# A change to a kernel

A Trainium2 kernel in raw Bass. Each change is traced through the code before it is run; then its result is given, and at the end why.

## The inputs

From the reference program:

~~~python
D_MODEL = 1024
BATCH = 1
SEQ = 256
DEPTH = 1
DEC_BATCH = 8
DEC_SEQ = 1
PAST_LEN = 2048
PAGE_SIZE = 128
D_CONV = D_MODEL
CONV_W = 3
D_SSM = D_MODEL
SSM_H = 16
SSM_GROUPS = D_SSM // SSM_H
STATE_N = 64
DT_MIN = 0.001
DT_MAX = 0.1
N_EXPERTS = 64
TOP_K = 8
N_ROUTE_GROUPS = 8
TOPK_GROUPS = 4
D_EXPERT = 256
D_SHARED = 256
ROUTED_SCALE = 2.5
LN_EPS = 1e-5
ALPHA = (2.0 * DEPTH) ** 0.25
BETA = (8.0 * DEPTH) ** -0.25
D_IN = 3 * D_CONV + D_SSM + 2 * D_MODEL
kernel_name = "hybrid_shortconv_s5_moe_decode_step"
F32 = jnp.float32
~~~

The reference program's inputs, by name, type and shape:

~~~text
x_prompt: float32 [1, 256, 1024]
x_sample: float32 [8, 1, 1024]
state_conv: float32 [1, 8, 2, 1024]
state_ssm_re: float32 [1, 8, 64, 64]
state_ssm_im: float32 [1, 8, 64, 64]
w_in: float32 [1, 1024, 6144]
b_in: float32 [1, 6144]
conv_w: float32 [1, 3, 1024]
w_conv_out: float32 [1, 1024, 1024]
a_re: float32 [1, 64, 64]
a_im: float32 [1, 64, 64]
log_dt: float32 [1, 64]
ssm_b_re: float32 [1, 64, 64, 16]
ssm_b_im: float32 [1, 64, 64, 16]
ssm_c_re: float32 [1, 64, 16, 64]
ssm_c_im: float32 [1, 64, 16, 64]
ssm_d: float32 [1, 1024]
w_glu: float32 [1, 1024, 1024]
b_glu: float32 [1, 1024]
w_ssm_out: float32 [1, 1024, 1024]
w_o: float32 [1, 1024, 1024]
ln1_g: float32 [1, 1024]
ln1_b: float32 [1, 1024]
w_router: float32 [1, 1024, 64]
router_bias: float32 [1, 64]
w_gate: float32 [1, 64, 1024, 256]
w_up: float32 [1, 64, 1024, 256]
w_down: float32 [1, 64, 256, 1024]
ws_gate: float32 [1, 1024, 256]
ws_up: float32 [1, 1024, 256]
ws_down: float32 [1, 256, 1024]
ln2_g: float32 [1, 1024]
ln2_b: float32 [1, 1024]
~~~

## The kernel

This version passes the check below. Parts that the changes do not touch are left out, as marked.

~~~python
from contextlib import ExitStack
import numpy as np
import concourse.bass as bass
from concourse import mybir
ALU = mybir.AluOpType
ACT = mybir.ActivationFunctionType
AX = mybir.AxisListType
F32 = mybir.dt.float32
I32 = mybir.dt.int32
BF16 = mybir.dt.bfloat16
P = 128
D = 1024
KC = D // P
LP = 256
NS = 8
T = LP + NS
G, H, N = 64, 16, 64
NT = G * N // P
PB = P // 32
SEG = 64
NSEG = LP // SEG
SS = NS // NSEG
ROW = SEG + SS
HC = KC // 2
E = 64
F = 256
FC = F // P
TOPK, RG, TOPG = 8, 8, 4
# ... lines 29 to 32 left out
TC = 3
US, CG, XC, BG, GA, GB, CONV, GLU, SSM, OUT = (i * KC for i in range(10))
STRIPS = 10 * KC
RING = 4
UNIT = 2
# ... lines 38 to 45 left out
V_LN = V_D + KC
# ... lines 47 to 50 left out
NV = V_RB + E
# ... lines 52 to 56 left out
class Steps:
    def __init__(self, eng, sem):
        self.eng, self.sem, self.n = eng, sem, 0
    def did(self, ins):
        ins.then_inc(self.sem, 1)
        self.n += 1
        return self.n
    def settle(self):
        self.eng.wait_ge(self.sem, self.n)
def build(nc, x_t, w_front, vecs, b_sm, c_sm, h0, conv_state, w_router, w_gu, w_dn,
          o_y, o_conv_p, o_conv_s, o_ssm_p, o_ssm_s):
    with ExitStack() as ctx:
        def sb(name, shape, dt=F32):
            return ctx.enter_context(nc.sbuf_tensor(name, shape, dt))
        def sem(name):
            return ctx.enter_context(nc.semaphore(name))
        def carve(flat, *shapes):
            at, out = 0, []
            for shape in shapes:
                n = int(np.prod(shape))
                names = "abcd"[:len(shape)]
                v = flat[:, at:at + n].rearrange(f"p ({' '.join(names)}) -> p {' '.join(names)}", **{m: k for m, k in zip(names, shape)})
                out.append(v)
                at += n
            assert at <= flat.shape[1], (at, flat.shape)
            return out
        SL = 64
        SLOTS = 4
        PAIRS = E // 2
        BIG = float(1 << 20)
        GU_BANK = 0
        SUM_BANKS = (1, 4, 5)
        MEAN_BANK, SQUARE_BANK = (4, 7), (7, 0)
        SHARED_BANKS = (7, 4, 2, 3)
        vec = sb("vec", [P, NV])
        ident = sb("ident", [P, P])
        ones = sb("ones", [P, P])
        tri = sb("tri", [P, P])
# ... lines 95 to 101 stand in the diff
        cgb = sb("cgb", [P, KC, T])
        xcb = sb("xcb", [P, KC, T])
        bgb = sb("bgb", [P, KC, T])
        ring = sb("ring", [P, RING, KC, P])
        low = sb("low", [P, 6 * D])
        high = sb("high", [P, 2 * NT * T + 4096 + 2 * NT * SEG + NT * ROW + 2 * NT * 32 + 2 * NT * NS])
        b_in_sm, bb, bT = carve(low[:], (2, NT, 32), (2, NT, 32), (2, KC, P))
        c_re_neg = low[:, 5 * D:6 * D].rearrange("p (t h) -> p t h", h=32)
        gab, gbb = carve(low[:], (KC, T), (KC, T))
        xt, prod, cosT, sinT, decay, cS, h0s = carve(
# ... lines 112 to 127 stand in the diff
        r_, x1, sq = xcb[:], cgb[:], us[:]
        acc = xcb[:]
        tok = [P, P, NS]
        x_dram = nc.dram_tensor("x_rows_dram", [T, D], F32, kind="Internal").ap()
        tokid = small[:, 0:TC]
        router_bias = sml[0:E, 23, 0:1]
        psum = ctx.enter_context(nc.psum_tensor("banks", [P, 8, 512], F32))
        Y_BANK = (4, 7)
        s_vec, s_x, s_b, s_c, s_h0, s_cst = (sem(n) for n in ("vec_loaded", "x_loaded", "b_loaded", "c_loaded", "h0_loaded", "cst_loaded"))
        slot_loaded = [sem(f"slot{i}_loaded") for i in range(RING)]
        strips_done = sem("strips_done")
# ... lines 139 to 168 left out
        stat_out = sem("stat_out")
# ... lines 170 to 184 left out
        rows_stored = sem("rows_stored")
        picks_ready = sem("picks_ready")
        counted = sem("counted")
        lists_ready = sem("lists_ready")
        iotas_ready = sem("iotas_ready")
        gathers_cleared = sem("gathers_cleared")
        shared_gu = sem("shared_gu")
        shared_silu = sem("shared_silu")
# ... lines 193 to 200 stand in the diff
        selected = sem("selected")
        idx_ready = sem("idx_ready")
        gathered = [sem(f"gathered{i}") for i in range(2)]
        turned = sem("turned")
        xg_ready = sem("xg_ready")
        gu_done = sem("gu_done")
        silu_done = sem("silu_done")
        hx_ready = sem("hx_ready")
        dn_done = sem("dn_done")
        gain_ready = sem("gain_ready")
        first_term = sem("first_term_ready")
        rest_ready = sem("rest_ready")
        second_term = sem("second_term_ready")
        y_split = sem("y_split")
        rows_moved = sem("rows_moved")
        h_turned = sem("h_turned")
        hT_ready = sem("hT_ready")
        numbers_ready = sem("token_numbers_ready")
        sw_ready = sem("sw_ready")
        combined = sem("combined")
        added = sem("added")
# ... lines 222 to 228 left out
            return prod[:, k % 2, i].rearrange("p (g t s) -> p g t s", t=UNIT, s=SEG)
        def with_sine(c, u, r):
            return prod[:, c % 2, 2 * u + r].rearrange("p (g t s) -> p g t s", t=UNIT, s=SEG)
        def prompt_part(r, k):
            return xt[:, r, :, UNIT * k:UNIT * k + UNIT, 0:SEG]
# ... lines 234 to 242 stand in the diff
                sp.dma_start(xT[:], x_t).then_inc(s_x, 16)
                sp.dma_start(ring[:, 0], w_front[0]).then_inc(slot_loaded[0], 16)
                sp.dma_start(b_in_sm, b_sm).then_inc(s_b, 16)
                for n in range(1, RING):
                    sp.dma_start(ring[:, n], w_front[n]).then_inc(slot_loaded[n], 16)
# ... lines 248 to 254 stand in the diff
                    if n == CONV + RING:
                        sp.wait_ge(u_ready, 1)
                        sp.dma_start(o_conv_p, cgb[:, :, LP - 2:LP]).then_inc(conv_stored, 16)
                        sp.dma_start(o_conv_s[:, :, 0], cst[:, :, 1]).then_inc(conv_stored, 16)
                        sp.dma_start(o_conv_s[:, :, 1], cgb[:, :, LP:T]).then_inc(conv_stored, 16)
                    if n == GLU + 2:
                        sp.wait_ge(fin_ready, 4)
                        sp.dma_start(o_ssm_p, sml[:, 18:20]).then_inc(ssm_stored, 16)
                        sp.dma_start(o_ssm_s, h0s).then_inc(ssm_stored, 16)
                        sp.wait_ge(y_ready_ssm, KC)
                        sp.dma_start(wr, w_router).then_inc(router_loaded, 16)
# ... lines 266 to 295 stand in the diff
                sp.wait_ge(conv_stored, 16 * 3)
                sp.wait_ge(ssm_stored, 16 * 2)
                sp.wait_ge(stored, 16 * (KC // 2))
            @block.gpsimd
            def _(pool):
                st = Steps(pool, pool_own)
                st.did(pool.memset(ones[:], 1.0))
                st.settle()
                pool.affine_select(out=ident[:], in_=ones[:], pattern=[[-1, P]], compare_op=ALU.is_equal,
# ... lines 305 to 309 left out
                for k in range(UNITS):
                    pool.wait_ge(demod_done, k + 1)
                    pool.tensor_tensor(prompt_part(0, k), half_prod(k, 0), half_prod(k, 1), ALU.add)
                    pool.tensor_tensor(prompt_part(1, k), half_prod(k, 2), half_prod(k, 3), ALU.subtract).then_inc(xt_made, 1)
# ... lines 314 to 320 left out
                for k in range(KC):
                    pool.tensor_scalar(wr_g[:, k], wr[:, k], vec[:, V_LN + k:V_LN + k + 1], None, ALU.mult).then_inc(gained, 1)
                pool.wait_ge(strips_done, STRIPS)
                pool.affine_select(out=before, in_=ones[:, 0:RG * RG].rearrange("p (g h) -> p g h", g=RG), pattern=[[1, RG], [-1, RG]],
                                   compare_op=ALU.is_gt, fill=0.0, base=0, channel_multiplier=0).then_inc(before_ready, 1)
                pool.memset(x_rows, 0.0).then_inc(gathers_cleared, 1)
                for b in range(2):
# ... lines 328 to 334 stand in the diff
                last_x = pool.to_reg(T - 1)
                def gather(u):
                    pool.sem_inc(rows_moved, 1)
                    pool.indirect_dma_start(x_rows[:, u], None, x_dram, bass.IndirectOffsetOnAxis(ap=idx[:, u:u + 1], axis=0),
                                            bounds_check=last_x, oob_is_err=False).then_inc(gathered[u], 16)
# ... lines 340 to 352 stand in the diff
                act.activation(sml[:, 8:10], sml[:, 8:10], ACT.Sin).then_inc(sines_ready, 1)
                act.wait_ge(s_vec, 16)
                def projected(n, out, func):
                    act.wait_ge(strips_done, n + 1)
                    act.activation(out[:, n % KC], psum[:, 5 + n % 2, 0:T], func,
                                   bias=vec[:, V_BIN + n:V_BIN + n + 1]).then_inc(bank_free[n % 2], 1)
                for n in range(US, TURN_AT):
                    projected(n, us, ACT.Identity)
                act.wait_ge(bt_turned, 1)
                for r in range(2):
                    act.activation(bT[:, r].rearrange("p (a c) s -> p a (c s)", a=2), psum[:, 2 * r:2 * r + 2, :], ACT.Copy).then_inc(bt_ready, 1)
                for n in range(TURN_AT, CG):
                    projected(n, us, ACT.Identity)
                for n in range(CG, XC):
                    projected(n, cgb, ACT.Identity)
                for n in range(XC, BG):
                    projected(n, xcb, ACT.Identity)
                for n in range(BG, GA):
                    projected(n, bgb, ACT.Identity)
# ... lines 372 to 376 left out
                act.activation(us[:], us[:], ACT.Gelu_apprx_tanh).then_inc(z_ready, 1)
                for n in range(GLU, SSM):
                    act.wait_ge(strips_done, n + 1)
# ... lines 380 to 390 left out
                act.activation(router_bias, psum[0:E, 1, 0:1], ACT.Copy).then_inc(bias_ready, 1)
# ... lines 392 to 394 left out
                act.activation(scores_t[0:E, 0:T], logits_t[0:E], ACT.Sigmoid, bias=router_bias).then_inc(scores_ready, 1)
                for n in range(KC):
                    act.wait_ge(x1_scaled, n + 1)
                    act.activation(x1[:, n], x1[:, n], ACT.Identity, bias=vec[:, V_LN + KC + n:V_LN + KC + n + 1]).then_inc(x1_ready, 1)
                for c in range(TC):
                    act.wait_ge(xrow_turned, c + 1)
                    act.activation(xrow[0:tok[c], c], psum[0:tok[c], 2 * (c % 2):2 * (c % 2) + 2].rearrange("p b f -> p (b f)"), ACT.Copy).then_inc(xrow_ready, 1)
# ... lines 402 to 434 stand in the diff
                    st.settle()
                V = vec
                a_re, a_im, ldt = (V[:, c:c + NT] for c in (V_ARE, V_AIM, V_LDT))
                S_ = [sml[:, i] for i in range(24)]
                dt_, ard, aid, mag, lr, li, fr, fi = S_[0:8]
                sin_, cos_, t0, t1, t2, t3 = S_[8:14]
                def exp(out, x):
# ... lines 442 to 449 left out
                    do(dve.tensor_scalar(t3.bitcast(I32), t0, 127.0, 8388608.0, ALU.add, ALU.mult))
# ... lines 451 to 463 left out
                st.settle()
                dve.sem_inc(angles_ready, 1)
# ... lines 466 to 480 left out
                do(dve.tensor_tensor(t2, t2, t3, ALU.subtract))
# ... lines 482 to 527 left out
                def turned_back(k):
# ... lines 529 to 532 left out
                    for r in range(2):
# ... lines 534 to 537 left out
                        last = dve.tensor_tensor(half_prod(k, with_sin), x_in, sn, ALU.mult)
                        if r == 1:
                            last.then_inc(demod_done, 1)
# ... lines 541 to 569 left out
                dve.sem_inc(scanned, 1)
# ... lines 571 to 576 left out
                dve.tensor_tensor(S_[18], c[0], c[1], ALU.subtract).then_inc(fin_ready, 1)
# ... lines 578 to 595 left out
                def convolution():
# ... lines 597 to 600 left out
                    dve.sem_inc(u_ready, 1)
# ... lines 602 to 617 left out
                    dve.sem_inc(v_ready, 1)
# ... lines 619 to 628 left out
                for n in range(CONV, GLU):
                    dve.wait_ge(strips_done, n + 1)
                    dve.tensor_tensor(bgb[:, n % KC], psum[:, 5 + n % 2, 0:T], gab[:, n % KC], ALU.mult).then_inc(bank_free[n % 2], 1)
                dve.wait_ge(z_ready, 1)
                dve.wait_ge(conv_stored, 16 * 3)
                for n in range(GLU, SSM):
                    dve.wait_ge(bank_free[n % 2], n // 2 + 1)
                    dve.tensor_tensor(cgb[:, n % KC], us[:, n % KC], xcb[:, n % KC], ALU.mult).then_inc(glu_ready, 1)
                for n in range(SSM, OUT):
                    c_ = n % KC
                    dve.wait_ge(strips_done, n + 1)
                    dve.tensor_tensor(gbb[:, c_], psum[:, 5 + n % 2, 0:T], gbb[:, c_], ALU.mult).then_inc(bank_free[n % 2], 1)
                    dve.wait_ge(bank_free[n % 2], n // 2 + 1)
                    dve.tensor_tensor(bgb[:, c_], gbb[:, c_], bgb[:, c_], ALU.add).then_inc(m_ready, 1)
                for n in range(OUT, STRIPS):
                    dve.wait_ge(strips_done, n + 1)
                    dve.scalar_tensor_tensor(xcb[:, n % KC], xT[:, n % KC], ALPHA, psum[:, 5 + n % 2, 0:T], ALU.mult, ALU.add).then_inc(bank_free[n % 2], 1)
                for b in range(2):
                    dve.wait_ge(bank_free[b], STRIPS // 2)
                def norm(nth, src):
                    dve.wait_ge(stat_out, 2 * nth + 1)
                    for n in range(KC):
                        dve.scalar_tensor_tensor(src[:, n], psum[:, MEAN_BANK[nth], 0:T], -1.0 / D, src[:, n], ALU.mult, ALU.add).then_inc(centered, 1)
                    dve.wait_ge(centered, KC * (nth + 1))
                    dve.wait_ge(stat_out, 2 * nth + 2)
                    do(dve.tensor_scalar(mu[:, 0], psum[:, SQUARE_BANK[nth], 0:T], 1.0 / D, EPS, ALU.mult, ALU.add))
                    do(dve.reciprocal(mu[:, 1], mu[:, 0]))
                    dve.sem_inc(var_ready, 1)
# ... lines 657 to 662 left out
                total, cm, over = small[:, 30:33], small[:, 33:34], small[:, 34:38]
                dve.memset(scores_t, 0.5).then_inc(scores_cleared, 1)
# ... lines 665 to 672 left out
                dve.tensor_tensor(logits_t[0:E], psum[0:E, 0, 0:T], mu[0:E, 0], ALU.mult).then_inc(logits_scaled, 1)
                for n in range(KC):
                    dve.scalar_tensor_tensor(x1[:, n], r_[:, n], vec[:, V_LN + n:V_LN + n + 1], mu[:, 0], ALU.mult, ALU.mult).then_inc(x1_scaled, 1)
# ... lines 676 to 690 left out
                do(dve.tensor_tensor(cmp, cmp, earlier, ALU.mult))
                do(dve.tensor_reduce(cnt, cmp, AX.X, ALU.add))
                do(dve.tensor_tensor(cmp, other, me, ALU.is_gt))
                do(dve.tensor_reduce(rank, cmp, AX.X, ALU.add))
                do(dve.tensor_tensor(rank, rank, cnt, ALU.add))
                do(dve.tensor_scalar(rank, rank, float(TOPG), GONE, ALU.is_ge, ALU.mult))
                gm = rank.rearrange("p c (g o) -> p c g o", o=1).broadcast_to([P, TC, RG, EG])
                do(dve.tensor_tensor(masked.rearrange("p c (g e) -> p c g e", g=RG), biased.rearrange("p c (g e) -> p c g e", g=RG), gm, ALU.add))
                for c in range(TC):
                    st.did(dve.max(top8[:, c, 0], masked[:, c]))
                st.settle()
                for c in range(TC):
                    st.did(dve.match_replace(left[:, c], top8[:, c, 0], masked[:, c], 3 * GONE))
                st.settle()
                do(dve.tensor_tensor(picked, left, masked, ALU.not_equal))
                st.did(dve.tensor_copy(pk[:, 0:2], picked[:, 0:2]))
                st.did(dve.tensor_copy(pk[0:NS, 2], picked[0:NS, 2]))
                st.settle()
                dve.sem_inc(picks_ready, 1)
                st.did(dve.tensor_scalar(left, pk, -1000.0, 1000.0, ALU.mult, ALU.add))
                do(dve.tensor_tensor(wts, scores, picked, ALU.mult))
# ... lines 712 to 714 left out
                do(dve.tensor_tensor(wts, wts, total.rearrange("p (c o) -> p c o", o=1).broadcast_to([P, TC, E]), ALU.mult))
                for term in range(2):
                    do(dve.tensor_copy(val[:, :, :, 0, term], wts))
                    do(dve.tensor_tensor(wts, wts, val[:, :, :, 0, term], ALU.subtract))
                do(dve.tensor_copy(val[:, :, :, 0, 2], wts))
                dve.wait_ge(counted, 1)
                st.did(dve.tensor_tensor(pos, psum[:, 6, 0:TC * E].rearrange("p (c e) -> p c e", c=TC), left, ALU.add))
                do(dve.tensor_reduce(cm, psum[:, 6, TC * E:TC * E + E], AX.X, ALU.max))
                def select(u, pair, nth):
                    p2 = pos[:, :, bass.ds(pair * 2, 2)]
                    dve.tensor_tensor(S[:, u].rearrange("p c (j s) -> p c j s", j=2),
                                      iota.rearrange("p (c j s) -> p c j s", c=1, j=1).broadcast_to([P, TC, 2, SL]),
                                      p2.rearrange("p c (j s) -> p c j s", s=1).broadcast_to([P, TC, 2, SL]), ALU.is_equal).then_inc(select_ready, 1)
                    dve.wait_ge(select_ready, nth)
                    dve.tensor_scalar(p2, p2, -float(SL), None, ALU.add).then_inc(shifted, 1)
                def indices(u, base):
                    for j in range(2):
                        h = slice(SL * j, SL * j + SL)
                        dve.tensor_reduce(meta[h, u], psum[h, 6, 6 * j:6 * j + 6].rearrange("p (q v) -> p q v", q=2), AX.X, ALU.add).then_inc(dve_idx, 1)
                    dve.wait_ge(dve_idx, base + 2)
                    dve.tensor_scalar(dest[:, u], meta[:, u, 1:2], 0.0, BIG, ALU.is_equal, ALU.mult).then_inc(dve_idx, 1)
                    dve.wait_ge(dve_idx, base + 3)
                    dve.scalar_tensor_tensor(idx[:, u:u + 1], meta[:, u, 1:2], -1.0, dest[:, u], ALU.add, ALU.add).then_inc(idx_ready, 1)
                for u in range(2):
                    select(u, u, u + 1)
                for i in range(4):
# ... lines 741 to 747 stand in the diff
                    indices(u, 3 * u)
                for f in range(FC):
# ... lines 750 to 797 stand in the diff
                dve.wait_ge(added, last + (KC + 1))
                norm(1, acc)
                for n in range(KC):
                    dve.scalar_tensor_tensor(x1[:, n], acc[:, n], vec[:, V_LN + 2 * KC + n:V_LN + 2 * KC + n + 1], mu[:, 0], ALU.mult, ALU.mult).then_inc(y_scaled, 1)
            @block.tensor
            def _(pe):
                pe.wait_ge(s_x, 16)
                def strip(n, rhs, rhs_ready=None, between=None):
# ... lines 806 to 808 left out
                    for k in range(KC):
                        if rhs_ready is not None:
                            pe.wait_ge(rhs_ready, k + 1)
                        ins = pe.matmul(psum[:, 5 + n % 2, 0:T], ring[:, n % RING, k], rhs[:, k], start=(k == 0), stop=(k == KC - 1))
                        if k == KC - 1:
                            ins.then_inc(strips_done, 1)
                        if between is not None:
                            between(k)
                def state_inputs(k, r):
# ... lines 818 to 822 left out
                    for j in range(UNIT):
                        i = (UNIT * k + j) % PB
                        rows = slice(32 * i, 32 * i + 32)
                        ins = pe.matmul(psum[:, 2 * r + j, 0:T], bT[rows, r, c, :], us[rows, c, :], start=True, stop=True)
                    ins.then_inc(bx_ready, 1)
                def outputs(c):
# ... lines 829 to 836 left out
                    for r in range(2):
                        for i in range(PB):
                            ins = pe.matmul(y_prompt[32 * i:32 * i + 32], (c_re_neg, cS[:, 1])[r][:, PB * c + i], with_sine(c, i // UNIT, r)[:, :, i % UNIT],
                                            start=False, stop=(r == 1))
                    ins.then_inc(y_ready_ssm, 1)
                for n in range(US, CG):
                    if n == TURN_AT:
                        pe.wait_ge(ident_ready, 1)
                        pe.wait_ge(bb_ready, 1)
                        for r in range(2):
                            for c in range(KC):
                                ins = pe.transpose(psum[:, 2 * r + c // 4, (c % 4) * P:(c % 4) * P + P],
                                                   bb[:, r, PB * c:PB * c + PB].rearrange("p t c -> p (t c)"), ident[:])
                        ins.then_inc(bt_turned, 1)
                    strip(n, xT)
                for n in range(CG, CONV):
# ... lines 853 to 860 left out
                    strip(n, xT, between=inputs_between if X_FROM <= n < X_FROM + KC else None)
# ... lines 862 to 867 left out
                for n in range(GLU, SSM):
                    strip(n, us)
                for n in range(SSM, OUT):
                    strip(n, cgb, rhs_ready=glu_ready if n == SSM else None)
# ... lines 872 to 876 left out
                for n in range(OUT, STRIPS):
                    strip(n, bgb, rhs_ready=m_ready if n == OUT else None)
                    if n > OUT:
                        sum_residual(n - 1 - OUT)
                sum_residual(KC - 1).then_inc(stat_out, 1)
                def sum_squares(nth):
                    for k in range(KC):
                        pe.wait_ge(squared, nth * KC + k + 1)
                        ins = column_sum(k, sq, SQUARE_BANK[nth])
                    ins.then_inc(stat_out, 1)
                pe.wait_ge(router_loaded, 16)
                for k in range(KC):
                    ins = pe.matmul(psum[0:E, 1, 0:1], wr[:, k], vec[:, V_LN + KC + k:V_LN + KC + k + 1], start=(k == 0), stop=(k == KC - 1))
                ins.then_inc(bias_out, 1)
                sum_squares(0)
                pe.wait_ge(gained, KC)
                for k in range(KC):
                    ins = pe.matmul(psum[0:E, 0, 0:T], wr_g[:, k], r_[:, k], start=(k == 0), stop=(k == KC - 1))
                ins.then_inc(logits_ready, 1)
                def turn_scores():
                    pe.wait_ge(scores_ready, 1)
                    for c in range(TC):
                        ins = pe.transpose(psum[:, 5, c * E:c * E + E], scores_t[0:E, c * P:c * P + P], ident[0:E, 0:E])
                    ins.then_inc(scores_turned, 1)
                def shared_in(f):
                    for k in range(KC):
                        if f == 0:
# ... lines 904 to 910 stand in the diff
                for c in range(TC):
                    if c == 2:
                        pe.wait_ge(xrow_ready, 1)
                    for k in range(KC):
                        ins = pe.transpose(psum[0:tok[c], 2 * (c % 2) + k // 4, (k % 4) * P:(k % 4) * P + P], x1[:, k, c * P:c * P + tok[c]], ident[:])
                    ins.then_inc(xrow_turned, 1)
                shared_in(1)
                pe.wait_ge(picks_ready, 1)
                for c in range(TC + 1):
                    for b in range(min(c + 1, TC)):
                        ins = pe.matmul(psum[:, 6, c * E:c * E + E], tri[:] if b == c else ones[:], pk[:, b], start=(b == 0), stop=(b == min(c, TC - 1)))
                ins.then_inc(counted, 1)
                def select(u, pair):
                    for c in range(TC):
                        ins = pe.matmul(psum[:, 6, 0:12], S[:, u, c], val[:, c, bass.ds(pair * 2, 2)].rearrange("p e q v -> p (e q v)"), start=(c == 0), stop=(c == TC - 1))
                    ins.then_inc(selected, 1)
                def turn(u):
                    for k in range(KC):
                        ins = pe.transpose(psum[:, 2 + k // 4, (k % 4) * P:(k % 4) * P + P], x_rows[:, u, k * P:k * P + P], ident[:])
                    ins.then_inc(turned, 1)
                pe.wait_ge(xrow_ready, TC)
                for u in range(2):
                    shared_in(2 + u)
                    pe.wait_ge(select_ready, u + 1)
                    if u:
                        pe.wait_ge(idx_ready, u)
                    select(u, u)
                pe.wait_ge(shared_h, FC)
                pe.wait_ge(dn_in[3], 16)
                for n in range(KC):
# ... lines 941 to 953 stand in the diff
                    ins.then_inc(combined, 1)
                def combine(u, first):
                    for n in range(KC):
# ... lines 957 to 1001 stand in the diff
                for n in range(KC):
                    if n > 2:
                        pe.wait_ge(added, last + (n - 1))
                    combine_chunk(n, 1)
# ... lines 1006 to 1008 left out
                sum_of_layer(KC - 1).then_inc(stat_out, 1)
                sum_squares(1)
def kernel(x_prompt, x_sample, state_conv, state_ssm_re, state_ssm_im,
# ... lines 1012 to 1031 left out
    bin_ = chunks(a(b_in)[0].reshape(6, D)[order])
# ... lines 1033 to 1047 left out
    def experts_in(g, u, n):
        w = np.concatenate([a(g).reshape(n, KC, P, F), a(u).reshape(n, KC, P, F)], axis=3)
        return w.transpose(0, 2, 1, 3).reshape(n, P, KC * 2 * F)
# ... lines 1051 to 1082 left out
~~~

## The check

Each version is built for the chip and then run in the instruction-level simulator with its race detector on. The run must end, and the outputs must be finite and agree with the reference within bounds. A version can fail by a data race, a semaphore race, a deadlock, NaN or inf, wrong values, a read of memory that it has not written, or a refusal by the build. The simulator fills memory that was never written with NaN and refuses most reads of bytes that still belong to an earlier tile.

## Change 1, to the kernel above

~~~diff
--- before.py
+++ after.py
@@ -95,7 +95,7 @@
         mu = sb("mu", [P, 3, T])
         sml = sb("sml", [P, 24, NT])
         cst = sb("cst", [P, KC, 2, NS])
-        rounds = sb("rounds", [P, 1], I32)
+        rounds = sb("rounds", [P, 2], I32)
         idx = sb("idx", [P, 2], mybir.dt.uint32)
         xT = sb("xT", [P, KC, T])
         us = sb("us", [P, KC, T])
@@ -112,16 +112,22 @@
             high[:], (2, NSEG, NT, ROW), (2, 4, UNIT * LP), (NT, SEG), (NT, SEG), (NT, ROW), (2, NT, 32), (2, NT, NS))
         x_rows, xg, y_flat = carve(low[:], (2, D), (2, KC, P), (2 * D,))
         y_terms, = carve(y_flat.bitcast(BF16)[:, 0:3 * D], (3, D))
-        y_rest = bgb[:].rearrange("p k t -> p (k t)")[:, 0:D]
-        gu, dn, xrow, wr = carve(high[:], (SLOTS, KC, 2 * F), (SLOTS, FC, D), (TC, D), (KC, E))
-        hT, sil, hT_sl, h_sl, sil_sl, scores, rt, top8, cmp, before, scores_t, logits_t = carve(
-            ring[:].rearrange("p s k m -> p (s k m)"), (FC, T), (FC, T), (FC, 2 * SL), (F,), (F,),
+        hT, sil = carve(y_flat, (FC, T), (FC, T))
+        y_rest, hT_sl, h_sl, sil_sl = carve(cgb[:].rearrange("p k t -> p (k t)"), (D,), (FC, 2 * SL), (F,), (F,))
+        gu_ring, dn_ring, wr, gu_4 = carve(high[:], (SLOTS, KC, 2 * F), (SLOTS, FC, D), (KC, E), (KC, 2 * F))
+        xrow, = carve(gu_4.rearrange("p k f -> p (k f)"), (TC, D))
+        scores, rt, top8, cmp, before, scores_t, logits_t = carve(
+            ring[:].rearrange("p s k m -> p (s k m)"),
             (TC, E), (5, TC, E), (TC, RG, 8), (TC, RG, RG), (RG, RG), (TC * P,), (T,))
-        val_flat, pos, s_flat, iota, pk, small, group = carve(
-            xT[:].rearrange("p k t -> p (k t)"), (TC * E * 3,), (TC, E), (2 * TC * SL,), (SL,), (TC, E), (64,), (3, TC, RG))
+        gu_5, = carve(ring[:].rearrange("p s k m -> p (s k m)"), (KC, 2 * F))
+        dn_4, = carve(bgb[:].rearrange("p k t -> p (k t)"), (FC, D))
+        dn_5, = carve(us[:].rearrange("p k t -> p (k t)"), (FC, D))
+        gu = [gu_ring[:, i] for i in range(SLOTS)] + [gu_4, gu_5]
+        dn = [dn_ring[:, i] for i in range(SLOTS)] + [dn_4, dn_5]
+        val_flat, pos, s_flat, iota, pk, small, group, token_no, sw_flat = carve(
+            xT[:].rearrange("p k t -> p (k t)"), (TC * E * 3,), (TC, E), (2 * TC * SL,), (SL,), (TC, E), (64,), (3, TC, RG), (T,), (T,))
         val, = carve(val_flat.bitcast(BF16), (TC, E, 2, 3))
         S, = carve(s_flat.bitcast(BF16), (2, TC, 2 * SL))
-        token_no, sw_flat = carve(us[:].rearrange("p k t -> p (k t)"), (T,), (T,))
         sw, = carve(sw_flat.bitcast(BF16), (2, T))
         wr_g = y_flat[:, D:D + KC * E].rearrange("p (k e) -> p k e", k=KC)
         meta, dest, gain = carve(sml[:].rearrange("p a t -> p (a t)"), (2, 2), (2, 1), (2, 1))
@@ -193,8 +199,8 @@
         shared_h = sem("shared_h")
         shared_dn = sem("shared_dn")
         shared_used = sem("shared_used")
-        gu_in = [sem(f"gu_slot{i}_loaded") for i in range(4)]
-        dn_in = [sem(f"dn_slot{i}_loaded") for i in range(4)]
+        gu_in = [sem(f"gu_slot{i}_loaded") for i in range(6)]
+        dn_in = [sem(f"dn_slot{i}_loaded") for i in range(6)]
         dve_idx = sem("dve_idx")
         shifted = sem("positions_shifted")
         select_ready = sem("select_ready")
@@ -234,9 +240,12 @@
         def samples(ap):
             return ap.rearrange("p t (g i) -> p g t i", i=SS)
         with nc.Block() as block:
-            def n_rounds(eng):
+            PER_ROUND = PAIRS // 2
+            TURNS = PER_ROUND - 1
+            MOST = PER_ROUND * (T // SL) + PER_ROUND - 1
+            def n_turns(eng):
                 eng.wait_ge(lists_ready, 1)
-                return eng.value_load(rounds[0:1, 0:1], min_val=1, max_val=5)
+                return eng.value_load(rounds[0:1, 0:1], min_val=TURNS, max_val=MOST)
             @block.sync
             def _(sp):
                 sp.dma_start(vec[:], vecs).then_inc(s_vec, 16)
@@ -248,7 +257,7 @@
                 sp.dma_start(h0s, h0).then_inc(s_h0, 16)
                 sp.dma_start(cst[:], conv_state).then_inc(s_cst, 16)
                 sp.dma_start(cS, c_sm).then_inc(s_c, 16)
-                parts = [("gu", E, 3), ("dn", E, 3), ("gu", 0, 0), ("gu", 1, 1), ("dn", 0, 0), ("dn", 1, 1), ("gu", 2, 2), ("dn", 2, 2)]
+                parts = [("gu", E, 3), ("dn", E, 3), ("gu", 2, 0), ("gu", 3, 1), ("dn", 2, 0), ("dn", 3, 1), ("gu", 4, 2), ("dn", 4, 2)]
                 for n in range(RING, STRIPS):
                     sp.wait_ge(strips_done, n - RING + 1)
                     sp.dma_start(ring[:, n % RING], w_front[n]).then_inc(slot_loaded[n % RING], 16)
@@ -266,30 +275,42 @@
                     if n > GLU + 2 and n % 2 == 0 and parts:
                         kind, e, s = parts.pop(0)
                         if kind == "gu":
-                            sp.dma_start(gu[:, s], w_gu[e]).then_inc(gu_in[s], 16)
+                            sp.dma_start(gu[s], w_gu[e]).then_inc(gu_in[s], 16)
                         else:
-                            sp.dma_start(dn[:, s], w_dn[e]).then_inc(dn_in[s], 16)
+                            sp.dma_start(dn[s], w_dn[e]).then_inc(dn_in[s], 16)
+                sp.wait_ge(strips_done, STRIPS)
+                sp.dma_start(dn[4], w_dn[0]).then_inc(dn_in[4], 16)
+                sp.wait_ge(stat_out, 2)
+                sp.dma_start(dn[5], w_dn[1]).then_inc(dn_in[5], 16)
                 for c in range(TC):
                     sp.wait_ge(xrow_ready, c + 1)
                     sp.dma_start(x_dram[c * P:c * P + tok[c]], xrow[0:tok[c], c]).then_inc(rows_stored, 16)
+                sp.wait_ge(rows_stored, 16 * TC)
+                sp.dma_start(gu[4], w_gu[0]).then_inc(gu_in[4], 16)
+                turns = n_turns(sp)
+                refills = sp.value_load(rounds[0:1, 1:2], min_val=TURNS - 1, max_val=MOST - 1)
+                sp.dma_start(gu[5], w_gu[1]).then_inc(gu_in[5], 16)
                 sp.wait_ge(shared_gu, 2 * FC)
-                sp.dma_start(gu[:, 3], w_gu[3]).then_inc(gu_in[3], 16)
+                sp.dma_start(gu[3], w_gu[5]).then_inc(gu_in[3], 16)
                 sp.wait_ge(shared_dn, KC)
-                sp.dma_start(dn[:, 3], w_dn[3]).then_inc(dn_in[3], 16)
-                R = n_rounds(sp)
-                all_gathered = sp.snap(R * (16 * PAIRS // 2) + 16)
-                with sp.Fori(1, R * (PAIRS // 2)) as q:
-                    for pair in range(2):
-                        sp.wait_ge(gu_done, q * 2 + (pair - 1))
-                        for s in (2 * pair, 2 * pair + 1):
-                            e = (q * SLOTS + s) % E
-                            sp.dma_start(gu[:, s], w_gu[bass.ds(e, 1)].rearrange("o p f -> (o p) f")).then_inc(gu_in[s], 16)
-                        sp.wait_ge(dn_done, q * 2 + (pair - 1))
-                        for s in (2 * pair, 2 * pair + 1):
-                            e = (q * SLOTS + s) % E
-                            sp.dma_start(dn[:, s], w_dn[bass.ds(e, 1)].rearrange("o p f -> (o p) f")).then_inc(dn_in[s], 16)
-                for u in range(2):
-                    sp.wait_ge(gathered[u], all_gathered)
+                sp.dma_start(dn[3], w_dn[5]).then_inc(dn_in[3], 16)
+                def refill(it, experts):
+                    sp.wait_ge(gu_done, it + 1)
+                    for j in range(2):
+                        s = 2 * (1 - u) + j
+                        sp.dma_start(gu[s], w_gu[bass.ds(experts[j], 1)].rearrange("o p f -> (o p) f")).then_inc(gu_in[s], 16)
+                    sp.wait_ge(dn_done, it + 1)
+                    for j in range(2):
+                        s = 2 * (1 - u) + j
+                        sp.dma_start(dn[s], w_dn[bass.ds(experts[j], 1)].rearrange("o p f -> (o p) f")).then_inc(dn_in[s], 16)
+                u = 1
+                refill(1, [6, 7])
+                all_gathered = sp.snap(turns * 16 + 32)
+                with sp.Fori(0, refills) as q:
+                    for u in (0, 1):
+                        it = q * 2 + (2 + u)
+                        refill(it, [(q * 4 + (8 + 2 * u + j)) % E for j in range(2)])
+                sp.wait_ge(gathered[0], all_gathered)
                 for h in range(KC // 2):
                     sp.wait_ge(y_ready, 2 * h + 2)
                     sp.dma_start(o_y[:, 2 * h:2 * h + 2], x1[:, 2 * h:2 * h + 2]).then_inc(stored, 16)
@@ -328,7 +349,6 @@
                     pool.wait_ge(bank_free[b], STRIPS // 2)
                 pool.iota(iota, pattern=[[1, SL]], base=0, channel_multiplier=0, allow_small_or_imprecise_dtypes=True).then_inc(iotas_ready, 1)
                 pool.iota(tokid, pattern=[[P, TC]], base=1, channel_multiplier=1, allow_small_or_imprecise_dtypes=True).then_inc(iotas_ready, 1)
-                pool.wait_ge(stat_out, 2)
                 pool.iota(token_no, pattern=[[1, T]], base=1, channel_multiplier=0, allow_small_or_imprecise_dtypes=True).then_inc(numbers_ready, 1)
                 pool.wait_ge(rows_stored, 16 * TC)
                 pool.wait_ge(gathers_cleared, 1)
@@ -340,13 +360,15 @@
                 for u in range(2):
                     pool.wait_ge(idx_ready, u + 1)
                     gather(u)
-                R = n_rounds(pool)
-                with pool.Fori(0, R * (PAIRS // 2)) as q:
-                    for u in range(2):
-                        it = q * 2 + u
-                        pool.wait_ge(idx_ready, it + 3)
-                        pool.wait_ge(turned, it + 1)
-                        gather(u)
+                turns = n_turns(pool)
+                def gather_next(it, u):
+                    pool.wait_ge(idx_ready, it + 3)
+                    pool.wait_ge(turned, it + 1)
+                    gather(u)
+                gather_next(0, 0)
+                with pool.Fori(0, turns) as q:
+                    for u in (1, 0):
+                        gather_next(q * 2 + (2 - u), u)
             @block.scalar
             def _(act):
                 act.wait_ge(angles_ready, 1)
@@ -402,33 +424,36 @@
                 act.wait_ge(shared_gu, 2 * FC)
                 for f in range(FC):
                     act.activation(sil[:, f], psum[:, SHARED_BANKS[f], 0:T], ACT.Silu).then_inc(shared_silu, 1)
-                R = n_rounds(act)
+                turns = n_turns(act)
                 def rows_in(u, it):
                     act.wait_ge(turned, it)
                     act.activation(xg[:, u].rearrange("p (b k) s -> p b (k s)", b=2), psum[:, 2:4], ACT.Copy).then_inc(xg_ready, 1)
                 rows_in(0, 1)
-                with act.Fori(0, R * (PAIRS // 2)) as q:
-                    for u in range(2):
-                        it = q * 2 + u
-                        act.wait_ge(gu_done, it + 1)
-                        act.wait_ge(hx_ready, it + 1)
-                        act.activation(sil_sl, psum[:, GU_BANK, 0:F], ACT.Silu).then_inc(silu_done, 1)
-                        act.wait_ge(h_turned, it + 1)
-                        act.activation(hT_sl.rearrange("p f s -> p (f s)"), psum[:, 7, 0:FC * 2 * SL], ACT.Copy).then_inc(hT_ready, 1)
+                def visit(it, u, first=False, last=False):
+                    act.wait_ge(gu_done, it + 1)
+                    if not first:
+                        act.wait_ge(hx_ready, it)
+                    act.activation(sil_sl, psum[:, GU_BANK, 0:F], ACT.Silu).then_inc(silu_done, 1)
+                    act.wait_ge(h_turned, it + 1)
+                    act.activation(hT_sl.rearrange("p f s -> p (f s)"), psum[:, 7, 0:FC * 2 * SL], ACT.Copy).then_inc(hT_ready, 1)
+                    if not last:
                         rows_in(1 - u, it + 2)
-                        act.wait_ge(dn_done, it + 1)
-                        act.wait_ge(combined, it * KC + 1)
-                        act.wait_ge(gain_ready, it + 1)
-                        act.activation(y_terms[:, 0], psum[:, 4:6].rearrange("p b f -> p (b f)"), ACT.Copy, scale=gain[:, u]).then_inc(first_term, 1)
-                        act.wait_ge(rest_ready, it + 1)
-                        act.activation(y_terms[:, 1], y_rest, ACT.Copy).then_inc(second_term, 1)
+                    act.wait_ge(dn_done, it + 1)
+                    act.wait_ge(gain_ready, it + 1)
+                    act.activation(y_terms[:, 0], psum[:, 4:6].rearrange("p b f -> p (b f)"), ACT.Copy, scale=gain[:, u]).then_inc(first_term, 1)
+                    act.wait_ge(rest_ready, it + 1)
+                    act.activation(y_terms[:, 1], y_rest, ACT.Copy).then_inc(second_term, 1)
+                visit(0, 0, first=True)
+                with act.Fori(0, turns) as q:
+                    for u in (1, 0):
+                        visit(q * 2 + (2 - u), u)
+                visit(turns * 2 + 1, 1, last=True)
                 squares(1, acc)
                 for n in range(KC):
                     act.wait_ge(y_scaled, n + 1)
                     act.activation(x1[:, n], x1[:, n], ACT.Identity, bias=vec[:, V_LN + 3 * KC + n:V_LN + 3 * KC + n + 1]).then_inc(y_ready, 1)
             @block.vector
             def _(dve):
-                dve.sem_inc(hx_ready, 1)
                 st = Steps(dve, dve_own)
                 def do(ins):
                     st.did(ins)
@@ -741,7 +766,8 @@
                     st.did(dve.tensor_scalar(over[:, i:i + 1], cm, float(SL * (i + 1)), None, ALU.is_gt))
                 st.settle()
                 do(dve.tensor_reduce(cm, over, AX.X, ALU.add))
-                do(dve.tensor_scalar(rounds[:], cm, 1.0, None, ALU.add))
+                st.did(dve.tensor_scalar(rounds[:, 0:1], cm, float(PER_ROUND), float(TURNS), ALU.mult, ALU.add))
+                do(dve.tensor_scalar(rounds[:, 1:2], cm, float(PER_ROUND), float(TURNS - 1), ALU.mult, ALU.add))
                 dve.sem_inc(lists_ready, 1)
                 for u in range(2):
                     dve.wait_ge(selected, u + 1)
@@ -750,48 +776,50 @@
                     dve.wait_ge(shared_silu, f + 1)
                     dve.wait_ge(shared_gu, FC + f + 1)
                     dve.tensor_tensor(hT[:, f], sil[:, f], psum[:, SHARED_BANKS[FC + f], 0:T], ALU.mult).then_inc(shared_h, 1)
-                R = n_rounds(dve)
+                turns = n_turns(dve)
                 for n in range(KC):
                     dve.wait_ge(shared_dn, n + 1)
                     dve.scalar_tensor_tensor(acc[:, n], x1[:, n], ALPHA, psum[:, 4 + n % 2, 0:T], ALU.mult, ALU.add).then_inc(shared_used, 1)
                 dve.wait_ge(numbers_ready, 1)
-                st.did(dve.memset(sw[:, 1], 0.0))
-                st.did(dve.memset(y_flat, 0.0))
-                st.settle()
                 dve.wait_ge(shared_used, KC)
-                dve.sem_inc(sw_ready, 1)
-                dve.sem_inc(y_split, 1)
                 dve.sem_inc(added, 1)
                 def add(n, first):
-                    dve.wait_ge(combined, first + (n + 2))
+                    dve.wait_ge(combined, first + (n + 1))
                     dve.tensor_tensor(acc[:, n], acc[:, n], psum[:, SUM_BANKS[n % 3], 0:T], ALU.add).then_inc(added, 1)
-                with dve.Fori(0, R * (PAIRS // 2)) as q:
-                    for u in range(2):
-                        it = q * 2 + u
-                        dve.wait_ge(idx_ready, it + 1)
-                        dve.tensor_scalar(sw[:, u], token_no, meta[:, u, 1:2], None, ALU.is_equal).then_inc(sw_ready, 1)
-                        dve.tensor_copy(gain[:, u], meta[:, u, 0:1]).then_inc(gain_ready, 1)
+                def visit(it, u, before=None, last=False):
+                    dve.wait_ge(idx_ready, it + 1)
+                    dve.tensor_scalar(sw[:, u], token_no, meta[:, u, 1:2], None, ALU.is_equal).then_inc(sw_ready, 1)
+                    dve.tensor_copy(gain[:, u], meta[:, u, 0:1]).then_inc(gain_ready, 1)
+                    if not last:
                         dve.wait_ge(selected, it + 1)
                         dve.wait_ge(shifted, it + 2)
                         select(u, (it + 2) % PAIRS, it + 3)
-                        dve.wait_ge(added, it * KC + 1)
+                    if before is not None:
+                        dve.wait_ge(added, before + 1)
                         for n in range(2):
-                            add(n, it * KC)
-                        dve.wait_ge(silu_done, it + 1)
-                        dve.tensor_tensor(h_sl, sil_sl, psum[:, GU_BANK, F:2 * F], ALU.mult).then_inc(hx_ready, 1)
+                            add(n, before)
+                    dve.wait_ge(silu_done, it + 1)
+                    dve.tensor_tensor(h_sl, sil_sl, psum[:, GU_BANK, F:2 * F], ALU.mult).then_inc(hx_ready, 1)
+                    if before is not None:
                         for n in range(2, KC):
-                            add(n, it * KC)
+                            add(n, before)
+                    if not last:
                         dve.wait_ge(selected, it + 3)
                         dve.wait_ge(turned, it + 1)
-                        dve.wait_ge(sw_ready, it + 2)
+                        dve.wait_ge(sw_ready, it + 1)
                         dve.wait_ge(gain_ready, it + 1)
                         indices(u, it * 3 + 6)
-                        dve.wait_ge(first_term, it + 1)
-                        dve.scalar_tensor_tensor(y_rest, psum[:, 4:6].rearrange("p b f -> p (b f)"), gain[:, u], y_terms[:, 0], ALU.mult, ALU.subtract).then_inc(rest_ready, 1)
-                        dve.wait_ge(rest_ready, it + 1)
-                        dve.wait_ge(second_term, it + 1)
-                        dve.tensor_tensor(y_terms[:, 2], y_rest, y_terms[:, 1], ALU.subtract).then_inc(y_split, 1)
-                last = dve.snap(R * (PAIRS * KC))
+                    dve.wait_ge(first_term, it + 1)
+                    dve.scalar_tensor_tensor(y_rest, psum[:, 4:6].rearrange("p b f -> p (b f)"), gain[:, u], y_terms[:, 0], ALU.mult, ALU.subtract).then_inc(rest_ready, 1)
+                    dve.wait_ge(rest_ready, it + 1)
+                    dve.wait_ge(second_term, it + 1)
+                    dve.tensor_tensor(y_terms[:, 2], y_rest, y_terms[:, 1], ALU.subtract).then_inc(y_split, 1)
+                visit(0, 0)
+                with dve.Fori(0, turns) as q:
+                    for u in (1, 0):
+                        visit(q * 2 + (2 - u), u, before=q * (2 * KC) + KC * (1 - u))
+                visit(turns * 2 + 1, 1, before=turns * (2 * KC))
+                last = dve.snap(turns * (2 * KC) + KC)
                 dve.wait_ge(added, last + 1)
                 for n in range(KC):
                     add(n, last)
@@ -904,7 +932,7 @@
                             pe.wait_ge(x1_ready, k + 1)
                             if k == KC // 2:
                                 turn_scores()
-                        ins = pe.matmul(psum[:, SHARED_BANKS[f], 0:T], gu[:, 3, k, f * P:f * P + P], x1[:, k], start=(k == 0), stop=(k == KC - 1))
+                        ins = pe.matmul(psum[:, SHARED_BANKS[f], 0:T], gu[3][:, k, f * P:f * P + P], x1[:, k], start=(k == 0), stop=(k == KC - 1))
                     ins.then_inc(shared_gu, 1)
                 pe.wait_ge(gu_in[3], 16)
                 shared_in(0)
@@ -941,13 +969,12 @@
                     if n > 1:
                         pe.wait_ge(shared_used, n - 1)
                     for f in range(FC):
-                        ins = pe.matmul(psum[:, 4 + n % 2, 0:T], dn[:, 3, f, n * P:n * P + P], hT[:, f], start=(f == 0), stop=(f == FC - 1))
+                        ins = pe.matmul(psum[:, 4 + n % 2, 0:T], dn[3][:, f, n * P:n * P + P], hT[:, f], start=(f == 0), stop=(f == FC - 1))
                     ins.then_inc(shared_dn, 1)
-                R = n_rounds(pe)
+                turns = n_turns(pe)
                 pe.wait_ge(gathered[0], 16)
                 turn(0)
                 pe.wait_ge(shared_used, KC)
-                pe.sem_inc(combined, 1)
                 def combine_chunk(n, u):
                     for term in range(3):
                         ins = pe.matmul(psum[:, SUM_BANKS[n % 3], 0:T], y_terms[:, term, n * P:n * P + P], sw[:, u], start=(term == 0), stop=(term == 2))
@@ -957,45 +984,51 @@
                         if n > 2:
                             pe.wait_ge(added, first + (n - 1))
                         combine_chunk(n, u)
-                with pe.Fori(0, R * (PAIRS // 2)) as q:
-                    for u in range(2):
-                        it = q * 2 + u
-                        pe.wait_ge(xg_ready, it + 1)
+                def visit(it, u, slots, loaded, before=None, gathers=None):
+                    pe.wait_ge(xg_ready, it + 1)
+                    for j in range(2):
+                        pe.wait_ge(gu_in[slots[j]], loaded[j])
+                    for k in range(KC):
                         for j in range(2):
-                            s = 2 * u + j
-                            pe.wait_ge(gu_in[s], q * 16 + (32 if s == 3 else 16))
-                        for k in range(KC):
-                            for j in range(2):
-                                ins = pe.matmul(psum[SL * j:SL * j + SL, GU_BANK, :], xg[:, u, k, SL * j:SL * j + SL], gu[:, 2 * u + j, k],
-                                                start=(k == 0), stop=(k == KC - 1))
-                        ins.then_inc(gu_done, 1)
-                        pe.wait_ge(y_split, it + 1)
-                        pe.wait_ge(sw_ready, it + 1)
-                        combine(1 - u, it * KC)
-                        pe.wait_ge(hx_ready, it + 2)
-                        for f in range(FC):
-                            ins = pe.transpose(psum[:, 7, f * P:f * P + P], h_sl[:, f * P:f * P + P], ident[:])
-                        ins.then_inc(h_turned, 1)
-                        pe.wait_ge(gathered[1 - u], q * 16 + 16 * (u + 1))
+                            ins = pe.matmul(psum[SL * j:SL * j + SL, GU_BANK, :], xg[:, u, k, SL * j:SL * j + SL], gu[slots[j]][:, k],
+                                            start=(k == 0), stop=(k == KC - 1))
+                    ins.then_inc(gu_done, 1)
+                    if before is not None:
+                        pe.wait_ge(y_split, it)
+                        pe.wait_ge(sw_ready, it)
+                        combine(1 - u, before)
+                    pe.wait_ge(hx_ready, it + 1)
+                    for f in range(FC):
+                        ins = pe.transpose(psum[:, 7, f * P:f * P + P], h_sl[:, f * P:f * P + P], ident[:])
+                    ins.then_inc(h_turned, 1)
+                    if gathers is not None:
+                        pe.wait_ge(gathered[1 - u], gathers)
                         turn(1 - u)
                         pe.wait_ge(select_ready, it + 3)
                         pe.wait_ge(idx_ready, it + 2)
                         select(u, (it + 2) % PAIRS)
-                        for j in range(2):
-                            s = 2 * u + j
-                            pe.wait_ge(dn_in[s], q * 16 + (32 if s == 3 else 16))
-                        pe.wait_ge(hT_ready, it + 1)
-                        pe.wait_ge(added, it * KC + (KC + 1))
-                        for h in range(2):
-                            for f in range(FC):
-                                for j in range(2):
-                                    ins = pe.matmul(psum[SL * j:SL * j + SL, 4 + h, :], hT_sl[:, f, SL * j:SL * j + SL],
-                                                    dn[:, 2 * u + j, f, h * 512:h * 512 + 512], start=(f == 0), stop=(f == FC - 1))
-                        ins.then_inc(dn_done, 1)
-                pairs = pe.snap(R * PAIRS)
-                last = pe.snap(R * (PAIRS * KC))
-                pe.wait_ge(y_split, pairs + 1)
-                pe.wait_ge(sw_ready, pairs + 1)
+                    for j in range(2):
+                        pe.wait_ge(dn_in[slots[j]], loaded[j])
+                    pe.wait_ge(hT_ready, it + 1)
+                    if before is not None:
+                        pe.wait_ge(added, before + (KC + 1))
+                    for h in range(2):
+                        for f in range(FC):
+                            for j in range(2):
+                                ins = pe.matmul(psum[SL * j:SL * j + SL, 4 + h, :], hT_sl[:, f, SL * j:SL * j + SL],
+                                                dn[slots[j]][:, f, h * 512:h * 512 + 512], start=(f == 0), stop=(f == FC - 1))
+                    ins.then_inc(dn_done, 1)
+                visit(0, 0, (4, 5), (16, 16), gathers=16)
+                with pe.Fori(0, turns) as q:
+                    n = q * 16 + 16
+                    visit(q * 2 + 1, 1, (0, 1), (n, n), before=q * (2 * KC), gathers=q * 16 + 32)
+                    visit(q * 2 + 2, 0, (2, 3), (n, q * 16 + 32), before=q * (2 * KC) + KC, gathers=q * 16 + 32)
+                n = turns * 16 + 16
+                visit(turns * 2 + 1, 1, (0, 1), (n, n), before=turns * (2 * KC))
+                pairs = pe.snap(turns * 2 + 2)
+                last = pe.snap(turns * (2 * KC) + KC)
+                pe.wait_ge(y_split, pairs)
+                pe.wait_ge(sw_ready, pairs)
                 def sum_of_layer(k):
                     pe.wait_ge(added, last + (k + 2))
                     return column_sum(k, acc, MEAN_BANK[1])
~~~

### Trace

1. Hunks in order.
 - `rounds` becomes [P,2].
 - Carves: `hT`, `sil` move to `y_flat`. `y_rest`, `hT_sl`, `h_sl`, `sil_sl` move to `cgb`. `wr` moves inside `high`, and `xrow` lies inside `gu_4`. `gu_5` takes `ring`, `dn_4` takes `bgb`, `dn_5` takes `us`. `token_no` and `sw` move to `xT`.
 - `gu_in`, `dn_in` grow to six.
 - `n_turns` replaces `n_rounds`.
 - SP: new expert/slot map, extra loads, `refill`.
 - Pool: the `stat_out` wait goes and the gathers are peeled.
 - Act, DVE, PE: visit 0 and the last visit are peeled. The starting increments of `hx_ready`, `sw_ready`, `y_split`, `combined` go, and so do two memsets.

2. Do the carves fit?
 - `high` holds 16896+4096+4096+2112+2048+512 = 29760 words. The new use is 16384+8192+512+4096 = 29184.
 - `xT` holds 2112. The use is 576+192+384+64+192+64+72+264+264 = 2072.
 - `cgb` holds 2112; 1024+256+256+256 = 1792.
 - `gu_5` is 4096, exactly `ring`. `dn_4` and `dn_5` are 2048 in 2112. `hT`+`sil` is 1056 in 2048.
 All fit.

3. `wr` now sits at `high` 24576..25088, the tail of `sinT` (23040..25088). Its load waits on `fin_ready` 4 and `y_ready_ssm` KC. The earlier code loaded `dn` slot 3 (22528..24576) into the same `sinT` behind those waits. `gu_4` is 25088..29184, over `decay` and `cS`, and ends below `h0s` at 29248, so the `o_ssm_s` store is untouched.

4. `xrow` shares `gu_4`. Can expert 0 land over rows still being stored? `sp.wait_ge(rows_stored, 16 * TC)` stands before `sp.dma_start(gu[4], w_gu[0])`, and 48 is the full count of three DMAs.

5. `gu_5` covers all of `scores`, `rt`, `top8`, `cmp`, `before`, `scores_t`, `logits_t`. Its load follows `n_turns(sp)`, hence `lists_ready`. DVE raises that after the settled `rounds` writes. `left` was consumed before. After it DVE uses `S`, `iota`, `pos`, `meta`, all outside `ring`. PE read `scores_t` before `scores_turned`, ahead of the DVE top-k work (its wait is in left-out lines). On the printed lines nothing in `ring` is alive.

6. `dn_4` in `bgb`: PE's last reader is the OUT strips, and SP waits for `strips_done` STRIPS. `dn_5` in `us`: the last readers are `sum_squares(0)`, and SP waits for `stat_out` 2. `squares(1, acc)` writes `us` again only after Act's last visit, whose `dn_done` covers PE's visit 0. `token_no` in `xT` is written after Pool's waits on `strips_done` and both `bank_free` at STRIPS // 2, so PE and DVE have finished with `xT`; the dropped `stat_out` wait guarded `us` only.

7. `cgb` is `x1`. Does Act's `sil_sl` write overtake DVE's `ALPHA` reads of `x1`? Act waits for `gu_done` 1, and PE reaches that matmul only past `pe.wait_ge(shared_used, KC)`. PE's own reads of `x1` are earlier matmuls, and the Trainium skill (TensorE page) states that matmuls complete in program order. `h_sl` and `y_rest` come later still on DVE, itself past `shared_used`.

8. `y_flat`: `sil` reaches word 1056 and `wr_g` starts at 1024. Act writes `sil` after `shared_gu` 4, later on PE than the logits matmul reading `wr_g`. `y_terms[:, 0]` (words 0..512) overwrites `hT`; Act waits for `dn_done` 1, after the shared down matmuls. `y_terms[:, 1]` overwrites `sil`, whose DVE reads finished with `shared_h`. The removed memset leaves no unwritten bytes: visit 0 writes all three terms before the first combine, in visit 1, and that combine reads `sw[:, 0]`, written in visit 0.

9. Trip counts. cm=0 gives turns 15 and refills 14, so visits = 1+30+1 = 32. cm=4 gives 79, 78 and 160 visits. `min_val` and `max_val` match.

10. Experts. Visit 0 uses slots 4,5 with experts 0,1. Visit 1 uses slots 0,1 with 2,3. Visit 2 uses slots 2,3 with 4,5. `refill(1,[6,7])`, u=1, fills slots 0,1 after `gu_done` 2, for visit 3. Loop q=0: u=0 gives it=2, slots 2,3, experts 8,9 for visit 4; u=1 gives it=3, slots 0,1, experts 10,11 for visit 5. The last, q=13, gives it=29, experts 62,63, for visit 31. `refill` reads `u` at call time, so it sees the loop value.

11. Load counts. Visit 2q+1 waits for 16q+16 on slots 0,1: 16, then 32. The last wait is 256, and loads are 1+1+14 = 16, or 256. Slot 2 at visit 30 (q=14) waits for 240, with 1+14 loads. Slot 3 waits for 256, with one more. Each refill is issued only after `gu_done` or `dn_done` of its slot's last reader, so no wait is met by the wrong DMA.

12. Gathers. `gathered[0]`: 1+1+15 = 17, 272 = turns*16+32. Visit 1 waits for 32, visit 29 for 256. `gathered[1]`: 16, so 256; visit 30 waits for 14*16+32 = 256. The surplus final gather needs `idx_ready` 33 and `turned` 31. DVE gives 2+31 = 33 and PE 1+31 = 32. SP waits for that surplus gather.

13. Shifted counters. `hx_ready`: PE wants it+1, Act wants it before reusing `sil_sl`. `combined`: add waits for before+n+1 with no initial one. `added` keeps its initial 1: chunk n>2 waits for before+n-1, met by add n-3. DVE's before is 16q for u=1 and 16q+8 for u=0, as on PE. The tail uses last = 248, pairs = 32; `y_split` and `sw_ready` both reach 32.

14. PSUM. Visit 0 writes bank 0 after `xrow_ready` TC, bank 7 after `shared_h`, and banks 4,5 after `shared_used`. Visit 1's combine writes banks 1,4,5 after `y_split` 1, which follows both readers of 4,5. Later down matmuls wait for `added` at before+KC+1. Bank 6 is reused after `idx_ready` it+2. No two engines meet in a bank.

15. Dropped or skipped waits. Act no longer waits on `combined`; `dn_done` it+1 follows that visit's combine on PE. DVE's last visit skips its `gain_ready` wait, but `first_term` comes from Act, which waited for it. `sw[:, u]` is rewritten at visit it after DVE's adds of visit it-1 saw the combine that read it.

16. Can it lock at the start? Visit 0 on PE needs `xg_ready` 1, `gu_in` 4 and 5, and `hx_ready` 1, then `gathered[1]` 16 and `select_ready` 3. SP's `gu[5]` waits on `lists_ready`, which needs nothing from SP's later queue. DVE selects pair 2 before `silu_done` 1. No cycle appears.

17. `rounds` columns are written by legal VectorE tensor_scalar instructions and settled before `lists_ready`. Values 15 to 79 are exact in fp32.

18. Weighing: no fault was found. The riskiest access is the `gu_5` load over the whole `ring`, closed by `n_turns(sp)` waiting on `lists_ready`. What remains is the left-out lines and unsnapped expressions such as `turns * 2 + 1` in waits. The forecast is that it passes.

Verdict before the run: it passes the check (chance of passing: 86 in 100).

### Result

The version deadlocked.

~~~text
DeadlockException: Deadlock detected!
simulate(): machine quiescent with 17 timeline(s) still parked — deadlock:
  core 0 I-1899: parked on SemWait { wait: SyncWait { sync_type: semaphore, id: 184, ant_name: Some("selected"), wait_mode: sem_ge_reg, wait_value: None, wait_reg: Some("DVE_tmp_1856") }, receive_overhead_ns: 11 }
  core 0 I-354: parked on SemWait { wait: SyncWait { sync_type: semaphore, id: 206, ant_name: Some("y_ready"), wait_mode: sem_ge_imm, wait_value: Some(2), wait_reg: None }, receive_overhead_ns: 0 }
  core 0 I-3640: parked on SemWait { wait: SyncWait { sync_type: semaphore, id: 198, ant_name: Some("y_split"), wait_mode: sem_ge_reg, wait_value: None, wait_reg: Some("PE_tmp_3554") }, receive_overhead_ns: 12 }
  core 0 I-3730: parked on SemWait { wait: SyncWait { sync_type: semaphore, id: 96, ant_name: Some("barrier_Pool_Activation_PE_DVE_SP_gather"), wait_mode: sem_ge_imm, wait_value: Some(4), wait_reg: None }, receive_overhead_ns: 8 }
  core 0 I-743: parked on SemWait { wait: SyncWait { sync_type: semaphore, id: 196, ant_name: Some("rest_ready"), wait_mode: sem_ge_reg, wait_value: None, wait_reg: Some("Activation_tmp_730") }, receive_overhead_ns: 8 }
[cut]
~~~

## Trying a fix

The printed part of the cut message has DVE on `selected`, PE on `y_split`, Activation on `rest_ready` and I-354 on `y_ready` 2. DVE's last call, `visit(turns * 2 + 1, 1, before=turns * (2 * KC))`, lacks `last=True`, contrary to step 15. It therefore waits for `selected` at it+3, which is 34 with turns 15. PE makes two selects up front and one in each of visits 0 to 30, 33 in all; its last visit has no `gathers` and selects nothing. DVE never reaches `rest_ready` 32, Activation stays there, and PE's tail waits for `y_split` 32. A repair can drop the next-pair work from DVE's last visit. An extra PE select would only serve a pair that nobody uses. Activation's last call has the flag, and PE's omits `gathers`.

~~~diff
--- before.py
+++ after.py
@@ -819,5 +819,5 @@
                     for u in (1, 0):
                         visit(q * 2 + (2 - u), u, before=q * (2 * KC) + KC * (1 - u))
-                visit(turns * 2 + 1, 1, before=turns * (2 * KC))
+                visit(turns * 2 + 1, 1, before=turns * (2 * KC), last=True)
                 last = dve.snap(turns * (2 * KC) + KC)
                 dve.wait_ge(added, last + 1)
~~~

With the flag, DVE's final visit waits only for counts the others reach: `idx_ready` 32 of 33, `silu_done` 32, `first_term` 32 and `second_term` 32. Then `y_split` reaches 32 and the tail runs with last = 248. The skipped `gain_ready` wait is covered by `first_term`, since Activation waits for the gain first. No memory is added. The remaining risk is a race or wrong values in the tail, which the deadlock hid. Chance of passing: 88 in 100.

The patched version passed the check.

The run confirms that the one added argument ends the deadlock and that the hidden tail passes; it was not run on a chip. The patch cures the fault and gives up no overlap. The other printed final calls need no mending. In the forecast, "waits only for counts the others reach" is false: `idx_ready` is DVE's own count, and the visit also waits on `added`, `combined` and `rest_ready`.

## Why change 1 failed

The deciding rule comes from the code: a wait above the total of all increments can never be met. Before the change PE, Activation and DVE each ran the same R · 32 visits. PE's selects came to 2 + 32R, exactly DVE's last `it + 3`, so the surplus preparation was matched on both sides. A chip would hang too, since the Trainium skill's page on debugging hangs lists unsatisfiable semaphore waits as a cause; this was not run.

The trace in hindsight. Step 15 states that "DVE's last visit skips its `gain_ready` wait". That is false: the wait stands under `if not last:`, and the failing version's call leaves `last` at `False`. The patched version makes the statement true.

Step 13 says that `y_split` reaches 32. In the failing version with turns = 15 it reaches 31, because visit 31 stops before that increment. Step 12's `idx_ready` total of 33 holds there only because DVE parks before the 34th; in the patched version it holds because the last visit skips `indices`.

Step 16 looked for a lock only at the start, and no step totalled `selected`. Reading the three final calls side by side, with their arguments, shows the mismatch before any run.

To carry over. When a loop's last trip is peeled on several engines, read the arguments of each engine's final call and compare its highest wait on each semaphore with the total of increments that all engines really make.
